# A change to a kernel

A Trainium2 kernel in raw Bass. Each change is traced through the code before it is run; then its result is given, and at the end why.

## The inputs

From the reference program:

~~~python
D_MODEL = 2048
BATCH = 1
SEQ = 512
DEPTH = 1
DEC_BATCH = 8
DEC_SEQ = 8
PAST_LEN = 4096
PAGE_SIZE = 128
D_PLE = 256
NORM_EPS = 1e-6
M_WIDTH = D_MODEL // 2
M_HEADS = 4
M_DH = M_WIDTH // M_HEADS
M_CONV = 4
M_CHUNK = 64
A_WIDTH = D_MODEL - M_WIDTH
A_HEADS = 16
A_DH = A_WIDTH // A_HEADS
A_KV = 4
A_GROUP = A_HEADS // A_KV
CMP_STRIDE = 16
CMP_LEN = 2 * CMP_STRIDE
CMP_HID = 64
SLC_BLK = 64
SLC_TOPN = 16
WINDOW = 512
Q_BLOCK = 128
KV_WIDTH = 6 * A_KV * A_DH
IN_SIZES = (M_WIDTH, M_WIDTH, M_WIDTH, M_HEADS, M_HEADS, A_WIDTH, KV_WIDTH, 3 * A_HEADS, A_WIDTH)
D_IN = sum(IN_SIZES)
SPLIT_AT = tuple(int(v) for v in np.cumsum(IN_SIZES)[:-1])
kernel_name = "hymba_mlstm_nsa_decoder_step"
~~~

The reference program's inputs, by name, type and shape:

~~~text
x_prompt: float32 [1, 512, 2048]
x_sample: float32 [8, 8, 2048]
cache_nsa_kv: float32 [1, 320, 128, 4, 4, 64]
cache_win_kv: float32 [1, 8, 512, 2, 4, 64]
state_mlstm_C: float32 [1, 8, 4, 256, 256]
state_mlstm_n: float32 [1, 8, 4, 256]
state_mlstm_m: float32 [1, 8, 4]
state_mlstm_conv: float32 [1, 8, 3, 1024]
page_table: int32 [8, 32]
p_prompt: float32 [1, 1, 512, 256]
p_sample: float32 [1, 8, 8, 256]
norm_w: float32 [1, 2048]
w_in: float32 [1, 2048, 6712]
m_conv_w: float32 [1, 4, 1024]
m_conv_b: float32 [1, 1024]
m_wq: float32 [1, 4, 256, 256]
m_wk: float32 [1, 4, 256, 256]
m_wv: float32 [1, 4, 256, 256]
m_b_i: float32 [1, 4]
m_b_f: float32 [1, 4]
m_norm_w: float32 [1, 4, 256]
a_q_norm: float32 [1, 64]
a_k_norm: float32 [1, 3, 64]
cmp_pe: float32 [1, 2, 32, 64]
cmp_w1: float32 [1, 2, 32, 64, 64]
cmp_w2: float32 [1, 2, 64, 64]
w_out: float32 [1, 2048, 2048]
ple_proj: float32 [1, 256, 2048]
ple_norm: float32 [1, 2048]
ple_gate: float32 [1, 2048, 2048]
~~~

## The kernel

This version passes the check below. Parts that the changes do not touch are left out, as marked.

~~~python
from contextlib import ExitStack
import numpy as np
import concourse.bass as bass
from concourse import mybir
F32 = mybir.dt.float32
F32R = mybir.dt.float32r
I32 = mybir.dt.int32
ALU = mybir.AluOpType
ACT = mybir.ActivationFunctionType
AX = mybir.AxisListType.X
P = 128
D = 2048
KD = D // P
TP = 512
NB = 8
TS = 8
TSA = NB * TS
T = TP + TSA
TILES = [(t, min(P, T - t)) for t in range(0, T, P)]
D_PLE = 256
PAST = 4096
PAGE = 128
NPG = PAST // PAGE
# ... lines 24 to 26 left out
AH, AD, KV = 16, 64, 4
GRP = AH // KV
AW = 1024
SEG, CLEN = 16, 32
BLK, TOPN = 64, 16
WIN = 512
CH = 512
# ... lines 34 to 38 left out
NCMP_S = PAST // SEG - 1
NBLK = PAST // BLK + 1
C_U, C_O, C_Z, C_IF, C_Q = 0, MW, 2 * MW, 3 * MW, 3 * MW + 2 * MH
C_KV = C_Q + AW
# ... lines 43 to 48 stand in the diff
    def __call__(self, ins):
# ... lines 50 to 52 left out
class Semaphores:
# ... lines 54 to 57 left out
    def __call__(self, name):
        handle = self.stack.enter_context(self.nc.semaphore(name))
# ... lines 60 to 78 left out
    return sum(1 for kind, _ in ITEMS[:j + 1] if kind in kinds)
def project_in(nc, B, a, o):
# ... lines 81 to 83 left out
    with Semaphores(nc) as sem, ExitStack() as ctx:
        sb = lambda n, s, d=F32: ctx.enter_context(nc.sbuf_tensor(n, s, d, side="right"))
        ps = lambda n, s: ctx.enter_context(nc.psum_tensor(n, s, F32))
# ... lines 87 to 91 left out
        rows = sb("p_rows", [P, 5, P])
# ... lines 93 to 95 left out
        row_gtf, part = sb("c_row_gtf", [P, 1]), sb("c_part", [32, 1])
# ... lines 97 to 100 left out
        mm = ps("mm", [P, 3, 2, CH])
# ... lines 102 to 107 left out
        xhi_done, xlo_done, squared, added, ssq_done, rs_ready = (sem(n) for n in (
            "xhi_done", "xlo_done", "squared", "added", "ssq_done", "rs_ready"))
        whi_done, wlo_done, half_done, evac = sem("whi_done"), sem("wlo_done"), sem("half_done"), sem("evac")
        cmp_split, sq_ready, sig_ready, gated = sem("cmp_split"), sem("sq_ready"), sem("sig_ready"), sem("gated")
# ... lines 112 to 115 left out
        block = ctx.enter_context(nc.Block())
# ... lines 117 to 470 left out
        def _(pool):
            step = Chain(pool, pool_step)
            g = nc.gpsimd
            step(g.memset(B.ident[:], 0.0))
            step(g.affine_select(out=B.ident[:], in_=B.ident[:], compare_op=ALU.not_equal, fill=1.0, base=0,
                                 pattern=[[-1, P]], channel_multiplier=1))
            g.iota(row[:], pattern=[[0, 1]], base=0, channel_multiplier=1)
            g.iota(col32, pattern=[[1, 32]], base=0, channel_multiplier=0, allow_small_or_imprecise_dtypes=True)
            g.iota(col128, pattern=[[1, P]], base=0, channel_multiplier=0)
            g.iota(part[:], pattern=[[0, 1]], base=0, channel_multiplier=1,
                   allow_small_or_imprecise_dtypes=True).then_inc(iotas, 1)
            step(g.memset(B.causal[:], 0.0))
            step(g.affine_select(out=B.causal[:], in_=B.causal[:], compare_op=ALU.is_ge, fill=NEG, base=0,
                                 pattern=[[-1, P]], channel_multiplier=1))
            step(g.memset(B.cmpmask[:], 0.0))
            g.affine_select(out=B.cmpmask[:], in_=B.cmpmask[:], compare_op=ALU.is_ge, fill=NEG, base=-(CLEN - 1),
                            pattern=[[P, 4], [-SEG, 32]], channel_multiplier=1).then_inc(ident_ready, 1)
            g.memset(B.upad[:, :, 0:CONV - 1], 0.0)
            pool.wait_ge(small_in, 16 * SMALL)
            g.tensor_copy(B.upad[:, :, PADW:].rearrange("p f (b x) -> p f b x", x=SPAD)[:, :, :, 0:CONV - 1], hist[:]).then_inc(padded, 1)
# ... lines 491 to 503 left out
def mlstm_heads(nc, B, a, o):
# ... lines 505 to 508 left out
    with Semaphores(nc) as sem, ExitStack() as ctx:
        sb = lambda n, s, d=F32, side=None: ctx.enter_context(nc.sbuf_tensor(n, s, d, side=side))
        ps = lambda n, s: ctx.enter_context(nc.psum_tensor(n, s, F32))
# ... lines 512 to 541 left out
        sg_in, stored = sem("m_sg_in"), sem("m_stored")
# ... lines 543 to 551 left out
        block = ctx.enter_context(nc.Block())
# ... lines 553 to 866 left out
        def _(dve):
# ... lines 868 to 943 left out
            v.tensor_scalar(B.grow[0:64, :], B.grow[0:64, :], B.bif[0:64, 0:1], None, ALU.add).then_inc(biased, 1)
# ... lines 945 to 970 left out
            for h in range(MH):
# ... lines 972 to 976 left out
                memories(h)
# ... lines 978 to 983 stand in the diff
        sb = lambda n, s, d=F32: ctx.enter_context(nc.sbuf_tensor(n, s, d))
        ps = lambda n, s: ctx.enter_context(nc.psum_tensor(n, s, F32))
        cpe = sb("cp_pe", [P, 2, 2, 8])
        first, second = sb("cp_first", [P, 4 * 32]), sb("cp_second", [P, 4 * 32])
        hid, gate = sb("cp_hid", [P, 4 * NC]), sb("cp_gate", [P, 4 * NC])
        hidg = sb("cp_hidg", [P, KV, NC])
# ... lines 990 to 995 stand in the diff
        bias_ready, dve_step, act_step = sem("cp_bias_ready"), sem("cp_dve"), sem("cp_act")
        block = ctx.enter_context(nc.Block())
        @block.sync
# ... lines 999 to 1004 stand in the diff
            pe.wait_ge(loaded, 32)
            for c in range(2):
                for i in range(16):
                    x, k = i // 8, i % 8
                    last = nc.tensor.matmul(pbias[64 * c:64 * c + 64, :], B.cw1[:, c, k, 64 * x:64 * x + 64], cpe[:, c, x, k:k + 1],
                                            start=i == 0, stop=i == 15)
            last.then_inc(biased, 1)
            for c in range(2):
                for k in range(8):
# ... lines 1014 to 1019 stand in the diff
            for j in range(GRP):
                for g in range(KV):
# ... lines 1022 to 1027 stand in the diff
            last.then_inc(t_done, 1)
        @block.scalar
        def _(act):
            s_ = nc.scalar
            step = Chain(act, act_step)
            act.wait_ge(biased, 1)
            s_.activation(B.hbias[:], pbias[:], ACT.Copy)
            s_.activation(B.hbias_neg[:], pbias[:], ACT.Copy, scale=-1.0).then_inc(bias_ready, 1)
            act.wait_ge(bias_ready, 1)
            for c in range(2):
                act.wait_ge(hid_done, c + 1)
                s_.activation(first[64 * c:64 * c + 64, :], ph[0:64, c, 0:P], ACT.Copy)
# ... lines 1040 to 1050 stand in the diff
            step = Chain(dve, dve_step)
            step(v.memset(B.vblk[:].rearrange("p g a d -> p (g a d)"), 0.0))
            dve.wait_ge(split, 2)
            v.tensor_tensor(hid[:], first[:, 0:4 * NC], second[:, 4:4 * NC + 4], ALU.add).then_inc(summed_up, 1)
            dve.wait_ge(exp_done, 1)
            step(v.tensor_scalar(gate[:], gate[:], 1.0, None, ALU.add))
            step(v.reciprocal(gate[:], gate[:]))
            v.scalar_tensor_tensor(hidg[:].rearrange("p g n -> p n g"), hid[:].rearrange("p (n g) -> p n g", g=KV), B.hbias[:, 0:1],
                                   gate[:].rearrange("p (n g) -> p n g", g=KV), ALU.add, ALU.mult).then_inc(hid_ready, 1)
            dve.wait_ge(kv_done, 1)
            for j in range(GRP):
                v.tensor_copy(B.vblk[32 * j:32 * j + NC, :, j, :], pv[32 * j:32 * j + NC, :].rearrange("p (g d) -> p g d", g=KV))
            kn = kf[0:NC]
            step(v.tensor_copy(kn, pk[0:NC, :].rearrange("p (g d) -> p g d", g=KV)))
            step(v.tensor_tensor(sq[0:NC], kn, kn, ALU.mult))
            v.tensor_reduce(ms[0:NC, :], sq[0:NC], AX, ALU.add).then_inc(ms_ready, 1)
# ... lines 1067 to 1078 stand in the diff
        pc, pcT = sb("a_pc", [P, KV, 4 * GRP, 32]), sb("a_pcT", [P, KV, TP])
# ... lines 1080 to 1088 stand in the diff
            "a_s", "a_max", "a_prob", "a_recip", "a_scaled", "a_t"))
        t_copied, o_done, out_ready = sem("a_copied"), sem("a_o"), sem("a_out")
        dve_step = sem("a_dve")
        block = ctx.enter_context(nc.Block())
# ... lines 1093 to 1117 stand in the diff
            def scores(d):
# ... lines 1119 to 1124 left out
                for g2 in range(2):
                    half = slice(64 * g2, 64 * g2 + 64)
# ... lines 1127 to 1142 left out
            def values(k):
# ... lines 1144 to 1159 stand in the diff
                for qt in range(4):
                    for j in range(GRP):
                        for g2 in range(2):
                            half = slice(64 * g2, 64 * g2 + 64)
                            c0 = (qt * GRP + j) * 32
                            last = mm(pS[:, gp, g2, c0:c0 + NC], B.qT[half, gp * GRP + j, qt * P:(qt + 1) * P],
                                      B.kcT[half, gp, 0:NC], start=True, stop=True)
                last.then_inc(cs_done, 1)
# ... lines 1168 to 1173 stand in the diff
                for qt in range(4):
                    last = tp(pT[:, g % 2, qt * P:(qt + 1) * P],
                              pc[:, g, qt * GRP:(qt + 1) * GRP, :].rearrange("p h n -> p (h n)"), B.ident[:])
                last.then_inc(ct_done, 1)
# ... lines 1178 to 1183 stand in the diff
            values(ND // 4 - 1)
        @block.scalar
        def _(act):
            s_ = nc.scalar
            def copied(d):
                f, y, qt = duos[d]
                k = d // 4
                act.wait_ge(t_done, d + 1)
                if qt == 0 and k >= 2:
                    act.wait_ge(o_done, k - 1)
                s_.activation(probT[:, k % 2, :, 0:qt + 1, qt * P:(qt + 1) * P],
                              pT[:, :, 0:(qt + 1) * P].rearrange("p x (t q) -> p x t q", q=P), ACT.Copy).then_inc(t_copied, 1)
            for g in range(KV):
                act.wait_ge(cm_ready, g + 1)
                s_.activation(pc[:, g, :, 0:NC], pc[:, g, :, 0:NC], ACT.Exp).then_inc(c_exp, 1)
# ... lines 1199 to 1204 stand in the diff
                if d >= 2:
                    act.wait_ge(t_done, d - 1)
                for g2 in range(2):
                    s_.activation(prob[:, d % 2, g2, 0:(qt + 1) * P], pS[:, d % 2, g2, 0:(qt + 1) * P], ACT.Exp, bias=nmx[:, d, g2:g2 + 1],
# ... lines 1209 to 1215 stand in the diff
            step = Chain(dve, dve_step)
            def compressed(g):
                pos = pc[:, g, :, 0:NC]
                dve.wait_ge(cs_done, g // 2 + 1)
                v.tensor_tensor(pc[:, g, :, :].rearrange("p (t h) n -> p t h n", h=GRP)[:, :, :, 0:NC],
                                pS[:, g // 2, g % 2, :].rearrange("p (t h n) -> p t h n", t=4, h=GRP)[:, :, :, 0:NC],
                                B.cmpmask[:, :, 0:NC].unsqueeze(2).to_broadcast([P, 4, GRP, NC]), ALU.add).then_inc(cs_read, 1)
# ... lines 1223 to 1238 left out
            def maximum(d):
                f, y, qt = duos[d]
                dve.wait_ge(s_done, d + 1)
                v.tensor_reduce(nmx[:, d, :], pS[:, d % 2, :, 0:(qt + 1) * P], AX, ALU.max, negate=True).then_inc(max_ready, 1)
            def scale(d):
                f, y, qt = duos[d]
                dve.wait_ge(recip, d + 1)
                for g2 in range(2):
                    g, j = head(f, g2)
                    col = (1 + y) * AH + g * GRP + j
                    p = prob[:, d % 2, g2, 0:(qt + 1) * P]
# ... lines 1250 to 1259 stand in the diff
            for g in range(KV):
                compressed_prob(g)
            maximum(0)
            for d in range(ND):
                invert(d)
                if d + 1 < ND:
                    maximum(d + 1)
# ... lines 1267 to 1283 stand in the diff
        probT = sb("s_probT", [P, 2, 4, P])
        pgp, imp, top = sb("s_pgp", [32, 264]), sb("s_imp", [32, 72]), sb("s_top", [32, 2, 8])
        bias = sb("s_bias", [P, NBLK])
# ... lines 1287 to 1289 left out
        az = sb("s_az", [P, 8, TSA])
        pw, pc = SC[:, 0:WIN + TSA], SC[:, 1024:1024 + NC]
        pcT = SC[:, 1280:1536].rearrange("p (n r) -> p n r", r=P)
        pwT = SC[:, 2048:2048 + 5 * P].rearrange("p (n r) -> p n r", r=P)
        csq = SC[:, 3072:3584]
# ... lines 1295 to 1305 stand in the diff
            "s_ws", "s_wm", "s_wprob", "s_wt", "s_wtr", "s_wo"))
        cs_done, cm_ready, c_exp, c_prob, ct_done, ct_ready, co_done = (sem(n) for n in (
            "s_cs", "s_cm", "s_cexp", "s_cprob", "s_ct", "s_ctr", "s_co"))
# ... lines 1309 to 1316 stand in the diff
        def load_kv(eng, b, q):
# ... lines 1318 to 1380 stand in the diff
                for nt in range(2):
# ... lines 1382 to 1384 left out
                last.then_inc(kv_done, 1)
            def keys_turned(b):
                pe.wait_ge(kcn_ready, b + 1)
# ... lines 1388 to 1391 left out
                last.then_inc(kt_done, 1)
            def window_scores(b):
                pe.wait_ge(wnd_in, 16 * (b + 1))
# ... lines 1395 to 1402 left out
            def compressed_scores(b):
                pe.wait_ge(kcT_ready, b + 1)
# ... lines 1405 to 1407 left out
            def compressed_turned(b):
                pe.wait_ge(c_prob, b + 1)
                pe.wait_ge(kc_copied, 2 * b + 2)
# ... lines 1411 to 1464 left out
            def values(b, q):
# ... lines 1466 to 1468 left out
                for i in range(4 if q < NQ else 1):
                    for g in range(KV):
                        rows, own = slice(32 * g, 32 * g + 32), half(g % 2)
# ... lines 1472 to 1485 left out
            pe.wait_ge(mine_ready, 1)
# ... lines 1487 to 1522 stand in the diff
                    if j >= 1:
                        values(b, j - 1)
            gather(NB - 1)
        @block.scalar
# ... lines 1527 to 1552 stand in the diff
            for b in range(NB):
# ... lines 1554 to 1556 left out
                s_.activation(pw[:, WIN:WIN + TSA], pO[:, 1, 256:256 + TSA], ACT.Exp, bias=mx[:, 13:14],
                              accum_out=rs[:, 14:15]).then_inc(w_prob, 1)
# ... lines 1559 to 1565 stand in the diff
                        n = min(P, NC - nt * P)
                        src = pT[0:n, nt, :].rearrange("p (g x) -> p g x", g=KV)[:, :, what * AD:(what + 1) * AD]
                        last = s_.activation(dst[0:n, nt, :].rearrange("p (g d) -> p g d", g=KV), src, ACT.Copy)
                    last.then_inc(kc_copied, 1)
# ... lines 1570 to 1576 stand in the diff
                act.wait_ge(cm_ready, b + 1)
                s_.activation(pc, pS[:, 0, 0:NC], ACT.Exp, bias=mx[:, 12:13], accum_out=rs[:, 12:13]).then_inc(c_exp, 1)
                act.wait_ge(ct_done, b + 1)
                for nt in range(2):
                    n = min(P, NC - nt * P)
                    last = s_.activation(pcT[0:n, nt, :], pT[0:n, 0, nt * P:(nt + 1) * P], ACT.Copy)
                last.then_inc(ct_ready, 1)
# ... lines 1584 to 1594 stand in the diff
                if c < NB:
                    act.wait_ge(pv_done, PARTS * b + 4)
                    load_kv(act, c, 1)
            act.wait_ge(B.win_kept, 16 * NB)
        @block.vector
# ... lines 1600 to 1616 stand in the diff
                dve.wait_ge(xa_done, b + 1)
                x = az[:, :, b * TS:(b + 1) * TS]
                v.tensor_tensor(x, x, pO[:, 0, 256:320].rearrange("p (f t) -> p f t", t=TS), ALU.mult).then_inc(out_ready, 1)
# ... lines 1620 to 1637 left out
            for g in range(KV):
                rows = slice(32 * g, 32 * g + 32)
                v.memset(diag[rows, half(g % 2)], 1.0)
                last = v.tensor_copy(pick[rows, 32 * (g // 2):32 * (g // 2) + 32], B.ident[rows, rows])
# ... lines 1642 to 1648 stand in the diff
            dve.wait_ge(az_in, 16)
            for b in range(NB):
# ... lines 1651 to 1659 left out
                dve.wait_ge(kc_copied, 2 * b + 1)
                step(v.tensor_tensor(csq, kcn[:].rearrange("p n c -> p (n c)"), kcn[:].rearrange("p n c -> p (n c)"), ALU.mult))
                v.tensor_reduce(kcms[:], csq.rearrange("p (x d) -> p x d", d=AD), AX, ALU.add).then_inc(ms_ready, 1)
                dve.wait_ge(rstd_ready, b + 1)
                k3 = kcn[:].rearrange("p n (g d) -> p (n g) d", d=AD)
                v.tensor_tensor(k3, k3, kcms[:].unsqueeze(2).to_broadcast([P, 2 * KV, AD]), ALU.mult).then_inc(kcn_ready, 1)
# ... lines 1666 to 1670 left out
                v.tensor_reduce(mx[:, 12:13], pS[:, 0, 0:NC], AX, ALU.max, negate=True).then_inc(cm_ready, 1)
# ... lines 1672 to 1675 left out
                v.tensor_copy(pgp[:, 1:1 + NC], pT[0:32, 1, 0:NC]).then_inc(pg_read, 1)
# ... lines 1677 to 1691 left out
                v.tensor_scalar(bias[:], pT[:, 1, 0:NBLK], NEG, None, ALU.mult).then_inc(bias_read, 1)
# ... lines 1693 to 1704 left out
                for j in range(PARTS):
# ... lines 1706 to 1708 left out
                    if j < NQ:
                        last = v.tensor_copy(probT[:, j % 2], pT[:, j % 2, :].rearrange("p (n r) -> p n r", r=P))
# ... lines 1711 to 1718 stand in the diff
                step(v.reciprocal(col[:, 1:2], col[:, 1:2]))
                step(v.tensor_tensor(col[:, 1:2], col[:, 1:2], gcol[:, 1, b:b + 1], ALU.mult))
                dve.wait_ge(pv_done, PARTS * (b + 1))
                for g in range(KV):
                    rows, own = slice(32 * g, 32 * g + 32), half(g % 2)
# ... lines 1724 to 1727 left out
        def _(pool):
            step = Chain(pool, pool_step)
            g = nc.gpsimd
            step(g.memset(mine[:], 1.0))
            step(g.affine_select(out=mine[:], in_=mine[:], compare_op=ALU.is_ge, fill=0.0, base=0, pattern=[[-TS, NB]], channel_multiplier=1))
            g.affine_select(out=mine[:], in_=mine[:], compare_op=ALU.is_ge, fill=0.0, base=TS - 1, pattern=[[TS, NB]],
                            channel_multiplier=-1).then_inc(mine_ready, 1)
def load_pages(eng, ptab, pages, dst, part, first, begin, end, sem):
    numbers = [eng.value_load(ptab[0:1, first + i:first + i + 1], min_val=0, max_val=pages.shape[0] - 1) for i in range(begin, end)]
    for i, page in zip(range(begin, end), numbers):
        eng.dma_start(dst[:, i, :], pages[bass.ds(page, 1), :, part * CH:(part + 1) * CH].rearrange("x p c -> p (x c)")).then_inc(sem, 16)
def project_out(nc, B, a, o):
    HALF, WCH = T // 2, 2 * P
    NC = D // WCH
    halves = [slice(0, HALF), slice(HALF, T)]
    with Semaphores(nc) as sem, ExitStack() as ctx:
        sb = lambda n, s, d=F32: ctx.enter_context(nc.sbuf_tensor(n, s, d))
        ps = lambda n, s: ctx.enter_context(nc.psum_tensor(n, s, F32))
# ... lines 1746 to 1750 left out
        sq, total, rstd, gate = sb("o_sq", [P, T]), sb("o_sumsq", [P, T]), sb("o_rstd", [P, T]), sb("o_gate", [P, 2, T])
        mm, pp, tr = ps("o_mm", [P, 2, 2, CH]), ps("o_pp", [P, 2, CH]), ps("o_tr", [P, 2, CH])
# ... lines 1753 to 1755 left out
        whi_done, wlo_done, mm_done, added = sem("o_whi_done"), sem("o_wlo_done"), sem("o_mm_done"), sem("o_added")
        squared, summed, ssq_done, rstd_ready = sem("o_squared"), sem("o_summed"), sem("o_ssq_done"), sem("o_rstd_ready")
        hhi_done, hlo_done = sem("o_hhi_done"), sem("o_hlo_done")
        scaled, gate_ready, y_ready, stored = sem("o_scaled"), sem("o_gate_ready"), sem("o_y_ready"), sem("o_stored")
        act_step, dve_step = sem("o_act"), sem("o_dve")
        block = ctx.enter_context(nc.Block())
# ... lines 1762 to 1901 left out
        def _(pool):
            for j in range(KD):
                pool.wait_ge(squared, j + 1)
                if j == 0:
                    nc.gpsimd.tensor_copy(total[:], sq[:]).then_inc(summed, 1)
                else:
                    pool.wait_ge(summed, j)
                    nc.gpsimd.tensor_tensor(total[:], total[:], sq[:], ALU.add).then_inc(summed, 1)
def slot_outs(units, slot, outdma, u, nstg):
    return sum(1 for v in outdma if v <= u and slot[v] % nstg == slot[u] % nstg)
def step_kernel(nc, a, o):
    ctx = ExitStack()
    with ctx:
        B = Buffers()
        sb = lambda n, s, d=F32: ctx.enter_context(nc.sbuf_tensor(n, s, d))
        B.ident = sb("ident", [P, P])
        B.ones = sb("ones", [P, P])
        B.eps = sb("eps", [P, 1])
        B.plenw = sb("plenw", [P, KD])
        mixers = ctx.enter_context(ExitStack())
        mix = lambda n, s, d=F32: mixers.enter_context(nc.sbuf_tensor(n, s, d))
        B.fold = mix("fold", [P, 32])
        B.unfold = mix("unfold", [32, P])
        B.winmask = mix("winmask", [P, TS])
        B.row_tf = mix("row_tf", [P, 1])
        B.col8 = mix("col8", [P, TS])
        B.normw = mix("normw", [P, KD])
        B.convw = mix("convw", [P, 8, CONV])
        B.convb = mix("convb", [P, 8])
        B.qnw = mix("qnw", [P, 1])
        B.knwc = mix("knwc", [P, 3])
        B.knw = mix("knw", [P, 3 * AD])
        B.cw2 = mix("cw2", [P, AD])
        B.bif = mix("bif", [P, 1])
        B.m0 = mix("m0_row", [MH, NB])
        B.ptab = mix("ptab", [1, NB * NPG], I32)
        B.hbias, B.hbias_neg = mix("hbias", [P, 1]), mix("hbias_neg", [P, 1])
        B.qblk = mix("qblk", [P, 2, NB, 64])
        B.ksel_new = mix("ksel_new", [P, 2, TSA])
        B.kwin_new = mix("kwin_new", [P, 2, TSA])
# ... lines 1942 to 1948 stand in the diff
        B.az_dram = nc.dram_tensor("az_scratch", (8, P, T), F32, kind="Internal").ap()
        with ExitStack() as prompt:
            hold = lambda c, n, s, d=F32: c.enter_context(nc.sbuf_tensor(n, s, d))
# ... lines 1952 to 1961 left out
            with ExitStack() as mixer:
                B.upad = hold(mixer, "upad", [P, 8, PADW + NB * SPAD])
                B.grow = hold(mixer, "grow", [P, T])
                project_in(nc, B, a, o)
# ... lines 1966 to 1975 stand in the diff
        mixers.close()
        project_out(nc, B, a, o)
def lay_out(i):
# ... lines 1979 to 1986 left out
    vt = kv[:, :, 3].reshape(npool, 128, 256)
# ... lines 1988 to 2048 left out
    prompt, sample = out["state_prompt"].transpose(0, 2, 1, 3), out["state_sample"].transpose(2, 0, 3, 1, 4)
# ... lines 2050 to 2054 left out
~~~

## The check

Each version is built for the chip and then run in the instruction-level simulator with its race detector on. The run must end, and the outputs must be finite and agree with the reference within bounds. A version can fail by a data race, a semaphore race, a deadlock, NaN or inf, wrong values, a read of memory that it has not written, or a refusal by the build. The simulator fills memory that was never written with NaN and refuses most reads of bytes that still belong to an earlier tile.

## Change 1, to the kernel above

~~~diff
--- before.py
+++ after.py
@@ -43,6 +43,10 @@
 C_G = C_KV + 6 * KV * AD
 C_AZ = C_G + 3 * AH
 NGATE = 2 * MH + 3 * AH
+UP = 8
+UC = UP * PAGE // SEG * KV
+NU = NB * NPG // UP
+UNITS_EARLY = 18
 class Chain:
     def __init__(self, eng, sem, base=0):
         self.eng, self.sem, self.base, self.n = eng, sem, base, 0
@@ -978,6 +982,41 @@
                 if h + 1 < MH:
                     arguments(h + 1)
                     weighted_keys(h + 1)
+def load_unit(sp, B, a, u):
+    if u >= 2:
+        sp.wait_ge(B.h_done, 2 * (u - 1))
+    numbers = [sp.value_load(B.ptab[0:1, u * UP + i:u * UP + i + 1], min_val=0, max_val=a["pages"].shape[0] - 1) for i in range(UP)]
+    for i, page in enumerate(numbers):
+        sp.dma_start(B.comp[:, (u % 2) * UP + i, :], a["pages"][bass.ds(page, 1), :, 0:CH].rearrange("x p c -> p (x c)")).then_inc(
+            B.comp_in[u % 2], 16)
+def hidden_step(nc, pe, B, pH, step):
+    half_unit, k = divmod(step, 8)
+    u, x = divmod(half_unit, 2)
+    if k == 0:
+        if x == 0:
+            pe.wait_ge(B.comp_in[u % 2], 16 * UP * (u // 2 + 1))
+        if half_unit >= 2:
+            pe.wait_ge(B.h_split, half_unit - 1)
+    slot = (u % 2) * UP
+    last = nc.tensor.matmul(pH[:, x, 0:UC], B.cw1[:, x, k, :], B.comp[:, slot:slot + UP, k * 64 + x * 32:k * 64 + x * 32 + 32],
+                            start=k == 0, stop=k == 7)
+    if k == 7:
+        last.then_inc(B.h_done, 1)
+def hidden_split(nc, act, B, pH, half_unit):
+    u, x = divmod(half_unit, 2)
+    c, q = divmod(u, NPG // UP)
+    rows = slice(64 * x, 64 * x + 64)
+    act.wait_ge(B.h_done, half_unit + 1)
+    if u >= 2:
+        act.wait_ge(B.h_sum, u - 1)
+    nc.scalar.activation(B.hid[rows, c, q * UC:(q + 1) * UC], pH[0:64, x, 0:UC], ACT.Copy)
+    nc.scalar.activation(B.htmp[rows, u % 2, :], pH[64:128, x, 0:UC], ACT.Copy).then_inc(B.h_split, 1)
+def hidden_added(nc, dve, B, u):
+    c, q = divmod(u, NPG // UP)
+    lost = 0 if q else KV
+    dve.wait_ge(B.h_split, 2 * u + 2)
+    x = B.hid[:, c, q * UC - KV + lost:(q + 1) * UC - KV]
+    nc.vector.tensor_tensor(x, x, B.htmp[:, u % 2, lost:UC], ALU.add).then_inc(B.h_sum, 1)
 def compress_prompt(nc, B, a):
     NC = NCMP_P
     with Semaphores(nc) as sem, ExitStack() as ctx:
@@ -990,6 +1029,7 @@
         sq, ms = sb("cp_sq", [32, KV, AD]), sb("cp_ms", [32, KV])
         kf = sb("cp_kf", [32, KV, AD])
         pbias, ph, pk, pv, pt = ps("cp_pbias", [P, 1]), ps("cp_ph", [P, 2, CH]), ps("cp_pk", [32, KV * AD]), ps("cp_pv", [P, KV * AD]), ps("cp_pt", [P, 2, 32])
+        pH = ps("cp_pH", [P, 2, UC])
         loaded, biased, hid_done, split, summed_up, exp_done, hid_ready = (sem(n) for n in (
             "cp_loaded", "cp_biased", "cp_hid_done", "cp_split", "cp_summed", "cp_exp", "cp_hid_ready"))
         kv_done, ms_ready, rstd_ready, k_ready, t_done = (sem(n) for n in ("cp_kv", "cp_ms_ready", "cp_rstd", "cp_kready", "cp_t"))
@@ -999,6 +1039,8 @@
         def _(sp):
             sp.dma_start(B.cw1[:], a["cmp_w1"]).then_inc(loaded, 16)
             sp.dma_start(cpe[:], a["cmp_pe"]).then_inc(loaded, 16)
+            load_unit(sp, B, a, 0)
+            load_unit(sp, B, a, 1)
             sp.wait_ge(loaded, 32)
         @block.tensor
         def _(pe):
@@ -1014,6 +1056,8 @@
                     last = nc.tensor.matmul(ph[:, c, 0:P], B.cw1[:, c, k, :], B.cmpin[:, :, k * 64 + c * 32:k * 64 + c * 32 + 32],
                                             start=k == 0, stop=k == 7)
                 last.then_inc(hid_done, 1)
+            for k in range(8):
+                hidden_step(nc, pe, B, pH, k)
             pe.wait_ge(hid_ready, 1)
             for g in range(KV):
                 nc.tensor.matmul(pk[0:NC, g * AD:(g + 1) * AD], hidg[0:64, g, :], B.cw2[0:64, :], start=True, stop=True)
@@ -1022,6 +1066,8 @@
                     last = nc.tensor.matmul(pv[32 * j:32 * j + NC, g * AD:(g + 1) * AD], hidg[64:128, g, :], B.cw2[64:128, :],
                                             start=True, stop=True)
             last.then_inc(kv_done, 1)
+            for k in range(8, 16):
+                hidden_step(nc, pe, B, pH, k)
             pe.wait_ge(k_ready, 1)
             for gp in range(2):
                 last = nc.tensor.transpose(pt[:, gp, 0:NC], kf[0:NC, 2 * gp:2 * gp + 2, :].rearrange("p x d -> p (x d)"), B.ident[0:NC, 0:NC])
@@ -1040,11 +1086,13 @@
                 s_.activation(second[64 * c:64 * c + 64, :], ph[64:128, c, 0:P], ACT.Copy).then_inc(split, 1)
             act.wait_ge(summed_up, 1)
             s_.activation(gate[:], hid[:], ACT.Exp, bias=B.hbias_neg[:, 0:1], scale=-1.0).then_inc(exp_done, 1)
+            hidden_split(nc, act, B, pH, 0)
             act.wait_ge(ms_ready, 1)
             step(s_.activation(ms[0:NC, :], ms[0:NC, :], ACT.Ln, bias=B.eps[0:NC, 0:1], scale=1.0 / AD))
             s_.activation(ms[0:NC, :], ms[0:NC, :], ACT.Exp, scale=-0.5).then_inc(rstd_ready, 1)
             act.wait_ge(t_done, 1)
             s_.activation(B.kcT[:, :, 0:NC], pt[:, :, 0:NC], ACT.Copy)
+            hidden_split(nc, act, B, pH, 1)
         @block.vector
         def _(dve):
             v = nc.vector
@@ -1067,12 +1115,15 @@
             dve.wait_ge(rstd_ready, 1)
             step(v.tensor_tensor(kn, kn, ms[0:NC, :].unsqueeze(2).to_broadcast([NC, KV, AD]), ALU.mult))
             v.tensor_tensor(kn, kn, B.knw[0:NC, 0:AD].unsqueeze(1).to_broadcast([NC, KV, AD]), ALU.mult).then_inc(k_ready, 1)
+            hidden_added(nc, dve, B, 0)
 def attend_prompt(nc, B, a, o):
     assert TP // BLK <= TOPN and TP <= WIN
     NC = NCMP_P
     NF = AH // 2
     duos = [(f, y, qt) for f in range(NF) for y in range(2) for qt in range(4)]
     ND = len(duos)
+    NAZ = 3
+    STEPS = 4
     with Semaphores(nc) as sem, ExitStack() as ctx:
         sb = lambda n, s, d=F32: ctx.enter_context(nc.sbuf_tensor(n, s, d))
         ps = lambda n, s: ctx.enter_context(nc.psum_tensor(n, s, F32))
@@ -1080,9 +1131,10 @@
         cmx, csum = sb("a_cmax", [P, KV, 4 * GRP]), sb("a_csum", [P, KV, 4 * GRP])
         prob, probT = sb("a_p", [P, 2, 2, TP]), sb("a_pT", [P, 2, 2, 4, TP])
         nmx, rs = sb("a_nmax", [P, ND, 2]), sb("a_rowsum", [P, ND, 2])
-        az, cat = sb("a_siluz", [P, 4, TP]), sb("a_cat", [P, 2, TP])
-        pS, pT, pO = ps("a_pS", [P, 2, 2, CH]), ps("a_pT2", [P, 2, CH]), ps("a_pO", [P, 2, CH])
-        az_in, stored = [sem(f"a_az_in{i}") for i in range(4)], [sem("a_stored0"), sem("a_stored1")]
+        az, cat = sb("a_siluz", [P, NAZ, TP]), sb("a_cat", [P, 2, TP])
+        pS, pT, pO = ps("a_pS", [P, 2, 2, CH]), ps("a_pT2", [P, 2, CH]), ps("a_pO", [P, CH])
+        pH = ps("a_pH", [P, 2, UC])
+        az_in, stored = [sem(f"a_az_in{i}") for i in range(NAZ)], [sem("a_stored0"), sem("a_stored1")]
         cs_done, cs_read, cm_ready, c_exp, c_prob, ct_done, ct_ready = (sem(n) for n in (
             "a_cs", "a_cs_read", "a_cm", "a_cexp", "a_cprob", "a_ct", "a_ct_ready"))
         s_done, max_ready, p_ready, recip, scaled, t_done = (sem(n) for n in (
@@ -1093,25 +1145,23 @@
         head = lambda f, g2: (2 * (f // GRP) + g2, f % GRP)
         @block.sync
         def _(sp):
+            for u in range(2, UNITS_EARLY + 2):
+                load_unit(sp, B, a, u)
+        @block.gpsimd
+        def _(pool):
             def gate(f):
-                if f >= 4:
-                    sp.wait_ge(out_ready, f - 3)
-                sp.dma_start(az[:, f % 4, :], B.az_dram[f, :, 0:TP]).then_inc(az_in[f % 4], 16)
-            for f in range(4):
+                if f >= NAZ:
+                    pool.wait_ge(out_ready, f - NAZ + 1)
+                pool.dma_start(az[:, f % NAZ, :], B.az_dram[f, :, 0:TP]).then_inc(az_in[f % NAZ], 16)
+            for f in range(NAZ):
                 gate(f)
             for f in range(NF):
-                first = f * (NPG // NF)
-                numbers = [sp.value_load(B.ptab[0:1, first + i:first + i + 1], min_val=0, max_val=a["pages"].shape[0] - 1)
-                           for i in range(NPG // NF)]
-                for i, page in enumerate(numbers):
-                    sp.dma_start(B.comp[:, first + i, :],
-                                 a["pages"][bass.ds(page, 1), :, 0:CH].rearrange("x p c -> p (x c)")).then_inc(B.comp0_in, 16)
-                sp.wait_ge(out_ready, f + 1)
-                sp.dma_start(B.cat_dram[8 + f, :, 0:TP], cat[:, f % 2, :]).then_inc(stored[f % 2], 16)
-                if f + 4 < NF:
-                    gate(f + 4)
+                pool.wait_ge(out_ready, f + 1)
+                pool.dma_start(B.cat_dram[8 + f, :, 0:TP], cat[:, f % 2, :]).then_inc(stored[f % 2], 16)
+                if f + NAZ < NF:
+                    gate(f + NAZ)
             for i in range(2):
-                sp.wait_ge(stored[i], 16 * NF // 2)
+                pool.wait_ge(stored[i], 16 * NF // 2)
         @block.tensor
         def _(pe):
             mm, tp = nc.tensor.matmul, nc.tensor.transpose
@@ -1144,16 +1194,16 @@
                 f, y = k // 2, k % 2
                 vt = (B.vsel, B.vwin)[y]
                 if y == 0:
-                    if f >= 2:
-                        pe.wait_ge(out_ready, f - 1)
+                    if f >= 1:
+                        pe.wait_ge(out_ready, f)
                     for g2 in range(2):
                         g, j = head(f, g2)
-                        mm(pO[64 * g2:64 * g2 + 64, f % 2, :], B.vblk[:, g, j, :], pcT[:, g, :], start=True, stop=False)
+                        mm(pO[64 * g2:64 * g2 + 64, :], B.vblk[:, g, j, :], pcT[:, g, :], start=True, stop=False)
                 pe.wait_ge(t_copied, 4 * k + 4)
                 for i in range(4):
                     for g2 in range(2):
                         g, j = head(f, g2)
-                        last = mm(pO[64 * g2:64 * g2 + 64, f % 2, i * P:TP], vt[:, i, g * AD:(g + 1) * AD],
+                        last = mm(pO[64 * g2:64 * g2 + 64, i * P:TP], vt[:, i, g * AD:(g + 1) * AD],
                                   probT[:, k % 2, g2, i, i * P:TP], start=False, stop=y == 1 and i == 3)
                 last.then_inc(o_done, 1)
             for gp in range(2):
@@ -1168,6 +1218,8 @@
             scores(0)
             scores(1)
             for g in range(KV):
+                for k in range(4):
+                    hidden_step(nc, pe, B, pH, 16 + 4 * g + k)
                 pe.wait_ge(c_prob, g + 1)
                 if g >= 2:
                     pe.wait_ge(ct_ready, g - 1)
@@ -1178,6 +1230,8 @@
             for d in range(ND):
                 if d + 2 < ND:
                     scores(d + 2)
+                for k in range(STEPS):
+                    hidden_step(nc, pe, B, pH, 32 + STEPS * d + k)
                 turned(d)
                 if d % 4 == 0 and d:
                     values(d // 4 - 1)
@@ -1199,6 +1253,8 @@
             for g in range(KV):
                 act.wait_ge(ct_done, g + 1)
                 s_.activation(pcT[:, g, :], pT[:, g % 2, :], ACT.Copy).then_inc(ct_ready, 1)
+                if g % 2:
+                    hidden_split(nc, act, B, pH, 2 + g // 2)
             for d in range(ND):
                 f, y, qt = duos[d]
                 act.wait_ge(max_ready, d + 1)
@@ -1209,7 +1265,10 @@
                                   accum_out=rs[:, d, g2:g2 + 1]).then_inc(p_ready, 1)
                 if d >= 1:
                     copied(d - 1)
+                if d >= 2 and d % 2 == 0:
+                    hidden_split(nc, act, B, pH, 4 + d // 2 - 1)
             copied(ND - 1)
+            hidden_split(nc, act, B, pH, 4 + ND // 2 - 1)
         @block.vector
         def _(dve):
             v = nc.vector
@@ -1250,10 +1309,10 @@
                     v.tensor_scalar(p, p, rs[:, d, g2:g2 + 1], B.gsig[:, qt, col:col + 1], ALU.mult, ALU.mult).then_inc(scaled, 1)
             def output(f):
                 dve.wait_ge(o_done, 2 * f + 2)
-                dve.wait_ge(az_in[f % 4], 16 * (f // 4 + 1))
+                dve.wait_ge(az_in[f % NAZ], 16 * (f // NAZ + 1))
                 if f >= 2:
                     dve.wait_ge(stored[f % 2], 16 * (f // 2))
-                v.tensor_tensor(cat[:, f % 2, :], pO[:, f % 2, :], az[:, f % 4, :], ALU.mult).then_inc(out_ready, 1)
+                v.tensor_tensor(cat[:, f % 2, :], pO[:], az[:, f % NAZ, :], ALU.mult).then_inc(out_ready, 1)
             step(v.memset(pc[:].rearrange("p g h n -> p (g h n)"), 0.0))
             for g in range(KV):
                 compressed(g)
@@ -1267,17 +1326,20 @@
                 scale(d)
                 if d % 8 == 2 and d >= 8:
                     output(d // 8 - 1)
+                if d % 4 == 1:
+                    hidden_added(nc, dve, B, 1 + d // 4)
             output(NF - 1)
+            hidden_added(nc, dve, B, 1 + ND // 4)
 def attend_samples(nc, B, a, o):
-    NC, NQ, QP, HP = NCMP_S, PAST // CH, NPG // 4, NPG // 2
+    NC, NQ, QP = NCMP_S, PAST // CH, NPG // 4
     NH, PARTS = KV * NC, NQ + 1
     with Semaphores(nc) as sem, ExitStack() as ctx:
         sb = lambda n, s, d=F32: ctx.enter_context(nc.sbuf_tensor(n, s, d))
         ps = lambda n, s: ctx.enter_context(nc.psum_tensor(n, s, F32))
-        comp, kvp = B.comp, sb("s_kv", [P, NPG, CH])
-        wnd, cw1, cw2 = sb("s_wnd", [P, 2 * 2 * WIN]), sb("cw1_sample", [P, 2, 8, P]), sb("s_cw2", [P, P])
+        kvp = sb("s_kv", [P, NPG, CH])
+        wnd, cw2 = sb("s_wnd", [P, 2 * 2 * WIN]), sb("s_cw2", [P, P])
         SC = sb("s_scores", [P, PAST + TSA])
-        first, second = sb("s_first", [P, KV * PAST // SEG]), sb("s_second", [P, KV * PAST // SEG])
+        sig = sb("s_sigmoid", [P, KV * PAST // SEG])
         hidg = sb("s_hidg", [P, KV, NC + 1])
         kcn, kcms = sb("s_kcn", [P, 2, KV * AD]), sb("s_kcms", [P, 2 * KV])
         kcT, vc = sb("s_kcT", [P, 2, 256]), sb("s_vc", [P, 2, KV * AD])
@@ -1295,11 +1357,11 @@
         turn_t, spreadg = SC[0:TSA, 0:TS], SC[0:TSA, TS:TS + 3 * P].rearrange("p (y c) -> p y c", y=3)
         chunk = lambda j: SC[:, j * CH:(j + 1) * CH] if j < NQ else SC[:, PAST:PAST + TSA]
         newmask = lambda b: B.newmask[:, b * TSA:(b + 1) * TSA]
-        gate = second[:, 0:NH]
+        gate = sig[:, 0:NH]
         half = lambda gp: slice(64 * gp, 64 * gp + 64)
         pS, pT, pO, pH = (ps(n, [P, 2, CH]) for n in ("s_pS", "s_pT", "s_pO", "s_pH"))
-        kv_in, comp_in = [sem(f"s_kv_in{i}") for i in range(4)], [sem(f"s_comp_in{i}") for i in range(2)]
-        cw1_in, az_in, wnd_in, stored = sem("s_cw1_in"), sem("s_az_in"), sem("s_wnd_in"), sem("s_stored")
+        kv_in = [sem(f"s_kv_in{i}") for i in range(4)]
+        az_in, wnd_in, stored = sem("s_az_in"), sem("s_wnd_in"), sem("s_stored")
         gate_parts, mine_ready, gates_done, gates_read, consts = (sem(n) for n in (
             "s_gate_parts", "s_mine_ready", "s_gates_done", "s_gates_read", "s_consts"))
         ws_done, wm_ready, w_prob, wt_done, wt_ready, wo_done = (sem(n) for n in (
@@ -1309,8 +1371,8 @@
         pg_read, sel_mask, bias_done, bias_read = sem("s_pg"), sem("s_selmask"), sem("s_bias_done"), sem("s_bias_read")
         ss_done, sc_evac, mx_ready, p_ready, t_done, t_copied, pv_done = (sem(n) for n in (
             "s_ss", "s_sce", "s_mxr", "s_p", "s_t", "s_tc", "s_pv"))
-        h_done, h_split, hid_sum, sig_ready, hid_ready, kv_done, kc_copied, ms_ready, rstd_ready, kcn_ready, kt_done, kcT_ready = (
-            sem(n) for n in ("s_h", "s_hsplit", "s_hsum", "s_sig", "s_hid", "s_kvd", "s_kcc", "s_ms", "s_rstd", "s_kcnr", "s_kt", "s_kcTr"))
+        sig_ready, hid_ready, kv_done, kc_copied, ms_ready, rstd_ready, kcn_ready, kt_done, kcT_ready = (
+            sem(n) for n in ("s_sig", "s_hid", "s_kvd", "s_kcc", "s_ms", "s_rstd", "s_kcnr", "s_kt", "s_kcTr"))
         x_ready, xa_done, out_ready = sem("s_x"), sem("s_xa"), sem("s_outr")
         act_step, dve_step, pool_step = sem("s_act_step"), sem("s_dve_step"), sem("s_pool_step")
         block = ctx.enter_context(nc.Block())
@@ -1318,63 +1380,36 @@
             load_pages(eng, B.ptab, a["pages"], kvp, 1, b * NPG, q * QP, (q + 1) * QP, kv_in[q])
         @block.sync
         def _(sp):
-            kept = {}
-            def numbers(c, i):
-                return sp.value_load(B.ptab[0:1, c * NPG + i:c * NPG + i + 1], min_val=0, max_val=a["pages"].shape[0] - 1)
-            def compression(c, part):
-                for i in range(part * HP, (part + 1) * HP):
-                    page = numbers(c, i)
-                    if i // QP in (0, 2):
-                        kept[c, i] = page
-                    sp.dma_start(comp[:, i, :], a["pages"][bass.ds(page, 1), :, 0:CH].rearrange("x p c -> p (x c)")).then_inc(comp_in[part], 16)
-            def keys_values(b, q):
-                for i in range(q * QP, (q + 1) * QP):
-                    page = kept.pop((b, i)) if b else numbers(b, i)
-                    sp.dma_start(kvp[:, i, :], a["pages"][bass.ds(page, 1), :, CH:2 * CH].rearrange("x p c -> p (x c)")).then_inc(kv_in[q], 16)
-            sp.dma_start(cw1[:], a["cmp_w1"]).then_inc(cw1_in, 16)
             sp.dma_start(wnd[:], a["win_pages"][0]).then_inc(wnd_in, 16)
-            keys_values(0, 0)
+            load_kv(sp, 0, 0)
             sp.dma_start(az[:], B.az_dram[:, :, TP:T].rearrange("f p t -> p f t")).then_inc(az_in, 16)
-            sp.wait_ge(h_done, 2)
-            compression(1, 0)
-            keys_values(0, 2)
-            sp.wait_ge(h_done, 4)
-            compression(1, 1)
+            load_kv(sp, 0, 2)
             for b in range(NB):
-                if b + 2 < NB:
-                    sp.wait_ge(h_done, 4 * (b + 1) + 2)
-                    compression(b + 2, 0)
+                u = UNITS_EARLY + 2 + 2 * b
+                if u < NU:
+                    load_unit(sp, B, a, u)
                 if b + 1 < NB:
                     sp.wait_ge(wo_done, b + 1)
                     sp.dma_start(wnd[:], a["win_pages"][b + 1]).then_inc(wnd_in, 16)
-                if b + 2 < NB:
-                    sp.wait_ge(h_done, 4 * (b + 1) + 4)
-                    compression(b + 2, 1)
+                if u + 1 < NU:
+                    load_unit(sp, B, a, u + 1)
                 if b + 1 < NB:
                     sp.wait_ge(pv_done, PARTS * b + 2)
-                    keys_values(b + 1, 0)
+                    load_kv(sp, b + 1, 0)
                     sp.wait_ge(pv_done, PARTS * b + 6)
-                    keys_values(b + 1, 2)
+                    load_kv(sp, b + 1, 2)
             sp.wait_ge(out_ready, NB)
             sp.dma_start(B.cat_dram[8:16, :, TP:T].rearrange("f p t -> p f t"), az[:]).then_inc(stored, 16)
             sp.wait_ge(stored, 16)
         @block.tensor
         def _(pe):
             mm, tp = nc.tensor.matmul, nc.tensor.transpose
-            def hidden(c, i, steps):
-                if c >= NB:
+            def hidden(b, i, steps):
+                half_unit = 2 * UNITS_EARLY + 4 * b + i
+                if half_unit >= 2 * NU:
                     return
-                cc, x = i // 2, i % 2
                 for k in steps:
-                    if k == 0:
-                        if c and x == 0:
-                            pe.wait_ge(comp_in[cc], 16 * HP * c)
-                        if 4 * c + i >= 2:
-                            pe.wait_ge(h_split, 4 * c + i - 1)
-                    last = mm(pH[:, x, :], cw1[:, x, k, :], comp[:, HP * cc:HP * cc + HP, k * 64 + x * 32:k * 64 + x * 32 + 32],
-                              start=k == 0, stop=k == 7)
-                    if k == 7:
-                        last.then_inc(h_done, 1)
+                    hidden_step(nc, pe, B, pH, 8 * half_unit + k)
             def second_layer(b):
                 pe.wait_ge(hid_ready, b + 1)
                 pe.wait_ge(t_copied, PARTS * b)
@@ -1487,36 +1522,31 @@
             for y in range(3):
                 last = mm(pO[:, 0, y * NB:(y + 1) * NB], spreadg[:, y, :], mine[:], start=True, stop=True)
             last.then_inc(gates_done, 1)
-            pe.wait_ge(cw1_in, 16)
-            pe.wait_ge(B.comp0_in, 16 * NPG)
-            for i in range(4):
-                hidden(0, i, range(8))
             pe.wait_ge(consts, 1)
             for b in range(NB):
-                c = b + 1
                 window_scores(b)
-                hidden(c, 0, range(8))
+                hidden(b, 0, range(8))
                 if b:
                     gather(b - 1)
                 second_layer(b)
-                hidden(c, 1, range(8))
+                hidden(b, 1, range(8))
                 keys_turned(b)
-                hidden(c, 2, range(0, 2))
+                hidden(b, 2, range(0, 2))
                 compressed_scores(b)
-                hidden(c, 2, range(2, 5))
+                hidden(b, 2, range(2, 5))
                 compressed_turned(b)
-                hidden(c, 2, range(5, 7))
+                hidden(b, 2, range(5, 7))
                 compressed_values(b)
                 window_turned(b)
-                hidden(c, 2, range(7, 8))
-                hidden(c, 3, range(0, 2))
+                hidden(b, 2, range(7, 8))
+                hidden(b, 3, range(0, 2))
                 window_values(b)
                 block_bias(b)
                 for j in range(PARTS):
                     scores(b, j)
                     if j in (2, 4, 6):
-                        hidden(c, 3, range(1 + j // 2, 2 + j // 2))
-                hidden(c, 3, range(5, 8))
+                        hidden(b, 3, range(1 + j // 2, 2 + j // 2))
+                hidden(b, 3, range(5, 8))
                 for j in range(PARTS + 1):
                     if j < PARTS:
                         turned(b, j)
@@ -1527,26 +1557,21 @@
         def _(act):
             s_ = nc.scalar
             step = Chain(act, act_step)
-            def split(c, i):
-                if c >= NB:
-                    return
-                cc, x = i // 2, i % 2
-                act.wait_ge(h_done, 4 * c + i + 1)
-                s_.activation(first[half(x), cc * CH:(cc + 1) * CH], pH[0:64, x, :], ACT.Copy)
-                s_.activation(second[half(x), cc * CH:(cc + 1) * CH], pH[64:128, x, :], ACT.Copy).then_inc(h_split, 1)
+            def split(b, i):
+                half_unit = 2 * UNITS_EARLY + 4 * b + i
+                if half_unit < 2 * NU:
+                    hidden_split(nc, act, B, pH, half_unit)
             def sigmoid(c, part):
                 if c >= NB:
                     return
                 if part == 0:
-                    act.wait_ge(hid_sum, c + 1)
-                    step(s_.activation(gate, first[:, 0:NH], ACT.Exp, scale=-1.0))
+                    act.wait_ge(B.h_sum, NPG // UP * (c + 1))
+                    step(s_.activation(gate, B.hid[:, c, 0:NH], ACT.Exp, bias=B.hbias_neg[:, 0:1], scale=-1.0))
                 elif part == 1:
                     step(s_.activation(gate, gate, ACT.Ln, bias=1.0))
                 else:
                     s_.activation(gate, gate, ACT.Exp, scale=-1.0).then_inc(sig_ready, 1)
             load_kv(act, 0, 1)
-            for i in range(4):
-                split(0, i)
             for part in range(3):
                 sigmoid(0, part)
             load_kv(act, 0, 3)
@@ -1559,7 +1584,7 @@
                 if b:
                     act.wait_ge(pv_done, PARTS * b)
                     load_kv(act, b, 3)
-                split(c, 0)
+                split(b, 0)
                 act.wait_ge(kv_done, b + 1)
                 for what, dst in ((0, kcn), (1, vc)):
                     for nt in range(2):
@@ -1570,7 +1595,7 @@
                 act.wait_ge(ms_ready, b + 1)
                 step(s_.activation(kcms[:], kcms[:], ACT.Ln, bias=B.eps[:, 0:1], scale=1.0 / AD))
                 s_.activation(kcms[:], kcms[:], ACT.Exp, scale=-0.5).then_inc(rstd_ready, 1)
-                split(c, 1)
+                split(b, 1)
                 act.wait_ge(kt_done, b + 1)
                 s_.activation(kcT[:, :, 0:NC], pS[:, 0, :].rearrange("p (g n) -> p g n", g=2)[:, :, 0:NC], ACT.Copy,
                               scale=B.knwc[:, 2:3]).then_inc(kcT_ready, 1)
@@ -1584,11 +1609,11 @@
                 act.wait_ge(wt_done, b + 1)
                 s_.activation(pwT[:, 0:4, :], pT[:, 0, :].rearrange("p (n r) -> p n r", r=P), ACT.Copy)
                 s_.activation(pwT[0:TSA, 4, :], pT[0:TSA, 1, 256:256 + P], ACT.Copy).then_inc(wt_ready, 1)
-                split(c, 2)
+                split(b, 2)
                 act.wait_ge(mx_ready, b + 1)
                 for j in range(PARTS):
                     if j == 2:
-                        split(c, 3)
+                        split(b, 3)
                     if j in (4, 5, 6):
                         sigmoid(c, j - 4)
                     s_.activation(chunk(j), chunk(j), ACT.Exp, bias=mx[:, 11:12], accum_out=rs[:, j:j + 1]).then_inc(p_ready, 1)
@@ -1600,17 +1625,16 @@
         def _(dve):
             v = nc.vector
             step = Chain(dve, dve_step)
-            def hidden_sum(c):
-                if c >= NB:
-                    return
-                dve.wait_ge(h_split, 4 * c + 4)
-                v.scalar_tensor_tensor(first[:, 0:NH], first[:, 0:NH], B.hbias[:, 0:1], second[:, KV:NH + KV], ALU.add, ALU.add).then_inc(hid_sum, 1)
+            def added(b, i):
+                u = UNITS_EARLY + 2 * b + i
+                if u < NU:
+                    hidden_added(nc, dve, B, u)
             def hidden_gated(c):
                 if c >= NB:
                     return
                 dve.wait_ge(sig_ready, c + 1)
-                v.tensor_tensor(hidg[:, :, 0:NC].rearrange("p g n -> p n g"), first[:, 0:NH].rearrange("p (n g) -> p n g", g=KV),
-                                gate.rearrange("p (n g) -> p n g", g=KV), ALU.mult).then_inc(hid_ready, 1)
+                v.scalar_tensor_tensor(hidg[:, :, 0:NC].rearrange("p g n -> p n g"), B.hid[:, c, 0:NH].rearrange("p (n g) -> p n g", g=KV),
+                                       B.hbias[:, 0:1], gate.rearrange("p (n g) -> p n g", g=KV), ALU.add, ALU.mult).then_inc(hid_ready, 1)
             def scaled(y, bank, by):
                 v.scalar_tensor_tensor(out[:, y, :], pO[:, bank, 0:P], by, diag[:], ALU.mult, ALU.mult).then_inc(x_ready, 1)
             def gathered(b):
@@ -1642,7 +1666,6 @@
             last.then_inc(consts, 1)
             dve.wait_ge(gates_done, 1)
             v.tensor_copy(gcol[:].rearrange("p y b -> p (y b)"), pO[:, 0, 0:3 * NB]).then_inc(gates_read, 1)
-            hidden_sum(0)
             hidden_gated(0)
             dve.wait_ge(consts, 1)
             dve.wait_ge(gates_read, 1)
@@ -1711,8 +1734,8 @@
                     else:
                         last = v.tensor_copy(probT[0:TSA, j % 2, 0, :], pT[0:TSA, j % 2, 0:P])
                     last.then_inc(t_copied, 1)
-                    if j == 2:
-                        hidden_sum(c)
+                    if j in (0, 2):
+                        added(b, j // 2)
                     if j == 6:
                         hidden_gated(c)
                 step(v.tensor_reduce(col[:, 1:2], rs[:, 0:PARTS], AX, ALU.add))
@@ -1942,7 +1965,9 @@
         B.vsel_new = mix("vsel_new", [TSA, KV * AD])
         B.vwin_new = mix("vwin_new", [TSA, KV * AD])
         B.gsig = mix("gsig", [P, 5, 3 * AH])
-        B.comp0_in, B.win_kept = (ctx.enter_context(nc.semaphore(n)) for n in ("comp0_in", "win_kept"))
+        B.win_kept = ctx.enter_context(nc.semaphore("win_kept"))
+        B.comp_in = [ctx.enter_context(nc.semaphore(f"comp_in{i}")) for i in range(2)]
+        B.h_done, B.h_split, B.h_sum = (ctx.enter_context(nc.semaphore(n)) for n in ("h_done", "h_split", "h_sum"))
         B.cat_dram = nc.dram_tensor("cat_scratch", (KD, P, T), F32, kind="Internal").ap()
         B.gates_dram = nc.dram_tensor("gates_scratch", (2, T, MW), F32, kind="Internal").ap()
         B.ch_dram = nc.dram_tensor("conv_scratch", (8, P, T), F32, kind="Internal").ap()
@@ -1966,10 +1991,12 @@
                 mlstm_heads(nc, B, a, o)
             B.wide = mixers.enter_context(nc.sbuf_tensor("wide", [P, NPG * CH], F32, side="right"))
             B.newmask = mixers.enter_context(nc.sbuf_tensor("newmask", [P, NB * (TSA + TS)], F32, side="right"))
-            B.cw1 = hold(prompt, "cw1_prompt", [P, 2, 8, P])
+            B.cw1 = mixers.enter_context(nc.sbuf_tensor("cw1", [P, 2, 8, P], F32, side="right"))
+            B.htmp = mixers.enter_context(nc.sbuf_tensor("hid_second", [P, 2, UC], F32, side="right"))
             B.kcT = hold(prompt, "kcT", [P, 2, 32])
             B.vblk = hold(prompt, "vblk", [P, KV, GRP, AD])
-            B.comp = B.wide[:].rearrange("p (n c) -> p n c", c=CH)
+            B.comp = B.wide[:, 0:2 * UP * CH].rearrange("p (n c) -> p n c", c=CH)
+            B.hid = B.wide[:, 2 * UP * CH:2 * UP * CH + NB * KV * PAST // SEG].rearrange("p (b c) -> p b c", b=NB)
             compress_prompt(nc, B, a)
             attend_prompt(nc, B, a, o)
         attend_samples(nc, B, a, o)
~~~

### Trace

1. Hunks in order.
- Constants: `UP=8`, `UC=8*128/16*4=256`, `NU=8*32/8=32`, `UNITS_EARLY=18`.
- New helpers `load_unit`, `hidden_step`, `hidden_split`, `hidden_added`, on `B.comp`, `B.hid`, `B.htmp`, `pH` and semaphores `comp_in[2]`, `h_done`, `h_split`, `h_sum`.
- `compress_prompt`: adds `pH [P,2,UC]`, loads of units 0 and 1, half units 0 and 1, splits and one sum.
- `attend_prompt`: `az` goes from 4 to 3 slots, `pO` to one bank, `pH [P,2,UC]` is new; gate loads and stores move to gpsimd; SP loads units 2 to 19; PE, ACT and DVE gain hidden work.
- `attend_samples`: drops `cw1`, `first`, `second` and its own semaphores, adds `sig`, and takes the remaining units.
- `step_kernel`: semaphores, `cw1` and `htmp` on the right side, `B.wide` cut into `comp` and `hid`.

2. Space. `comp` takes 2*8*512=8192 floats, `hid` takes 8*4*256=8192, and `wide` holds 32*512=16384: exact. `htmp` adds 2 KiB in `attend_prompt`, where `az` gives back 2 KiB; `cw1` only moves between holders there. In `attend_samples` the removed 8 KiB `cw1` and 4 KiB array pay for the persistent `cw1` and `htmp`. PSUM in `attend_prompt`: 4+2+1+1=8 banks. It fits.

3. Do the unit counts meet? Compression does steps 0..15 (half units 0, 1). In `attend_prompt`, `16 + 4 * g + k` gives 16..31 (half units 2, 3), then `32 + STEPS * d + k` with d=0..63 gives 32..287 (half units 4..35). ACT splits 2 and 3 at g=1 and 3, then `4 + d // 2 - 1`: d=2 gives 4, d=62 gives 34, the tail gives 35. DVE adds unit 0, then `1 + d // 4`: d=1 gives 1, d=61 gives 16, the tail gives 17. Samples continue with half unit 36+4b+i; b=6 ends at 63 and b=7 returns. All 64 are covered once.

4. Can a load overwrite a slot still being read? `sp.wait_ge(B.h_done, 2 * (u - 1))`: unit 2 waits for 2, the end of unit 0 in the same slot; unit 20 waits for 38, the end of unit 18. The last matmul carries the increment, and the Trainium skill's TensorE page states that matmuls complete in program order. PE waits `16 * UP * (u // 2 + 1)`: 128 for units 0 and 1, 256 for units 2 and 3. Unit u+2 cannot increment that semaphore until unit u has been consumed, so no partial counts mix.

5. `hid` and `htmp`. Unit q writes columns 256q..256q+255; the sum touches 256q-4..256q+251, or 0..251 with `lost=KV` at q=0. The four columns from the preceding unit are ordered by `h_split`. Before reusing an `htmp` slot, ACT waits `h_sum >= u - 1`, which covers unit u-2. At q=3 the sum ends at column 1019, and `NH=1020` is what is read. The bias now enters through `hbias_neg` in the exponential and through `hbias` in the gated product, the same mathematics as before.

6. Could these waits close a cycle? PE at even d starts half unit 4+d/2 and needs `h_split >= 3+d/2`; that split is in ACT iteration d-2, which depends on turned(d-3). DVE at d=5 needs half unit 5, split in ACT iteration 4, whose `copied(3)` needs only scale(3). In samples, at b=6 ACT j=4 needs `h_sum` 32; DVE supplies it at j=2 from `split(6, 3)` at ACT j=2. No cycle.

7. Single `pO`: values(2) at PE d=12 waits `out_ready >= 1`, from DVE d=10, which needs `o_done` 2 from PE d=8. The gate for f=3 waits `out_ready >= 1` and reuses slot 0; DVE awaits 16*(3//3+1)=32 on that slot. The stores end with 64 on each semaphore. These close.

8. `pH = ps("cp_pH", [P, 2, UC])` is 2*256*4 = 2048 bytes per partition. Both x halves fit in one bank, whereas samples keep `[P, 2, CH]`, two banks. Does anything separate PE writing one half from ACT reading the other? The wait is `if half_unit >= 2: pe.wait_ge(B.h_split, half_unit - 1)`, which covers only half unit h-2, the one of equal x. Half unit h-1 may still be unread.

9. First occurrence, in compression: ACT runs `hidden_split(nc, act, B, pH, 0)` after `exp_done` and `h_done >= 1`. PE runs steps 8..15 after `hid_ready`, which DVE raises from `exp_done` through an add, a reciprocal and a product. Half unit 1 has no `h_split` wait. No edge runs from the split to these matmuls, or back.

10. Middle trip in `attend_prompt`: ACT at d=10 splits half unit 8 after h_done 9, while PE at d=10 starts half unit 9 after only `h_split >= 8`, meaning half units 0..7. ACT reads `pH[0:64, 0, 0:256]` and `pH[64:128, 0, 0:256]`; PE writes `pH[:, 1, 0:256]` on all 128 partitions: same bank, all four quadrants, disjoint columns. The Trainium skill's PSUM page says that two engines in one bank and quadrant at once raise a collision, disjoint columns included, and that software must guard by bank and quadrant.

11. Does the shared bank also spoil sums? The x=0 group finishes before x=1 starts, and `start` clears bits, not data; the next x=0 group starts afresh. No wrong value comes from the flags.

12. Weighing: counts, slots, waits and space hold. The remaining fault is the one-bank `pH`, whose neighbouring half units are ordered only two apart. It arises already in compression and recurs on every pair in `attend_prompt`. The forecast is a PSUM bank conflict, reported as a race; doubt remains only over whether the detector works at bank granularity for disjoint columns.

Verdict before the run: it fails with a data race (chance of passing: 33 in 100).

### Result

The version failed with a data race.

~~~text
PsumBankConflict: PSUM bank conflict (core 0): PE WRITE(cp_pH) and the earlier Activation READ(cp_pH) both use PSUM bank 6, partitions 0-31, and nothing orders them: the earlier instruction is Activation instruction #491 and engine PE is only synchronized with Activation instructions through #490.
Prior Instruction I-9788 : ACT Activation wait:S[h_done]>=1 out=[dt.float32@wide_set+8192:[[16384, 64], [1, 256]]] in=[dt.float32@cp_pH_set:[[512, 64], [1, 256]], 0, 1, 0] func=ActivationFunctionType.Copy 
Current Instruction I-9762 :  PE Matmult out=[dt.float32@cp_pH_set+256:[[512, 128], [1, 256]]] in=[dt.float32@wide_set+32:[[16384, 128], [512, 8], [1, 32]], dt.float32@cw1_set+1024:[[2048, 128], [1, 128]]] start_tensor_calc=True stop_tensor_calc=False tile_size=(128, 128) tile_position=(0, 0) 
~~~

## Trying a fix

Steps 8 and 9 found this: I-9762 writes `cp_pH_set+256` for half unit 1 in bank 6 while I-9788, Activation #491, reads half unit 0. The shared `hidden_step` must wait for every earlier split; `attend_prompt` has all eight banks taken, so a second bank cannot serve there.

~~~diff
--- before.py
+++ after.py
@@ -996,6 +996,6 @@
         if x == 0:
             pe.wait_ge(B.comp_in[u % 2], 16 * UP * (u // 2 + 1))
-        if half_unit >= 2:
-            pe.wait_ge(B.h_split, half_unit - 1)
+        if half_unit >= 1:
+            pe.wait_ge(B.h_split, half_unit)
     slot = (u % 2) * UP
     last = nc.tensor.matmul(pH[:, x, 0:UC], B.cw1[:, x, k, :], B.comp[:, slot:slot + UP, k * 64 + x * 32:k * 64 + x * 32 + 32],
~~~

Each half unit now starts after its predecessor's split, and each split follows `h_done`, so reads and writes of the one-bank `pH` alternate. The risk is a new cycle. In `attend_prompt`, PE trip d needs the split at the end of ACT trip d, whose `copied(d - 1)` needs only the earlier `turned(d - 1)`. Compression and the samples also place each needed split before the next PE dependency. Counts and space stay; a hidden second fault remains possible. Chance of passing: 77 in 100.

The patched version passed the check.

The run bears out the fault and its cure; the patched version was not run on a chip. The stricter wait suits the one-bank buffers but also binds the samples, where `s_pH` keeps two banks: they give up overlap between PE and the preceding split, more order than needed. Of the forecast: `copied(d - 1)` may also wait `o_done`, but only at odd d. Half units start only at even d, and at d=0 the needed split is the one that ACT makes at g=3. The samples' order partly rests on left-out lines.

## Why change 1 failed

The deciding rule is the Trainium skill's PSUM page: two engines in one bank and quadrant at once collide, disjoint columns included, giving status 1004 and wrong reads. Before the change `s_pH` was `[P, 2, CH]`, one bank per `x`, so a wait that covered only the previous use of the same half was enough. A chip would be harmed whenever the two overlap in time (not run).

The trace in hindsight. Two clauses overreach: "recurs on every pair" in step 12, and in step 6 "in ACT iteration d-2", which holds from d=4 on; at d=0 and d=2 the needed split is in ACT's loop over `g`. Step 9 decided it, with the pair that the message names. Recounting agrees: 2048 bytes for `pH`, steps 0..15, 16..31 and 32..287, unit 20 waiting for 38, and eight PSUM banks in `attend_prompt`.

The result settles the doubt of step 12: the checker objects by bank and partitions even for disjoint columns. The middle trip of step 10 was not reached by the failing run. `scores(d)` is partly left out, so the later pairs are only likely. Half units 3 and 4 are an exception: `scores(2)`, which PE issues before step 32, overwrites the `pS` slot that ACT's exponential at d=0 reads, so it must come after that exponential, and ACT issues the split of half unit 3 before it. The patched version's wait in `hidden_step` covers the pairs of `attend_prompt` as well, though no run shows whether the check would have refused them by themselves.

To carry over. When an accumulator shared by two engines shrinks so that two halves fall into one 2 KiB PSUM bank on the same quadrants, recheck each wait by bank and quadrant: one that covers only the previous use of the same half leaves the neighbouring half's read unordered, unless something else orders it.
